# A change to a kernel

A Trainium2 kernel in raw Bass for eight cores. Each change is traced through the code before it is run; then its result is given, and at the end why.

## The inputs

From the reference program:

~~~python
D_MODEL = 1024
BATCH = 1
SEQ = 1024
DEPTH = 1
DEC_BATCH = 8
DEC_SEQ = 1
PAST_LEN = 8192
PAGE_SIZE = 128
MIX_WIDTH = D_MODEL
MLSTM_WIDTH = MIX_WIDTH // 2
N_MLSTM_HEADS = 4
MLSTM_HEAD_DIM = MLSTM_WIDTH // N_MLSTM_HEADS
POOL_WIDTH = MIX_WIDTH - MLSTM_WIDTH
POOL_WINDOWS = (2, 4, 8, 16)
N_POOL_GROUPS = len(POOL_WINDOWS)
POOL_GROUP_DIM = POOL_WIDTH // N_POOL_GROUPS
POOL_BUF = max(POOL_WINDOWS) - 1
D_FF = -(-8 * D_MODEL // (3 * 256)) * 256
CHUNK = 128
IN_COLS = 4 * MLSTM_WIDTH + 2 * N_MLSTM_HEADS + POOL_WIDTH
EPS = 1e-6
kernel_name = "hymba_mlstm_multiscale_pool_decoder_step"
_drawn_inputs = setup_inputs
def setup_inputs(seed: int = 0) -> dict:
    key = jax.random.key(seed)
    ks = jax.random.split(key, 20)
    H, dh = N_MLSTM_HEADS, MLSTM_HEAD_DIM
    nrm = jax.random.normal
    f32 = jnp.float32
    b_i = 0.1 * nrm(ks[6], (DEPTH, H), f32)
    b_f = 3.0 + 0.5 * nrm(ks[7], (DEPTH, H), f32)
    return {
        "x_prompt": nrm(ks[0], (BATCH, SEQ, D_MODEL), f32),
        "x_sample": nrm(ks[1], (DEC_BATCH, DEC_SEQ, D_MODEL), f32),
        "state_mlstm_C": 0.05 * nrm(ks[2], (DEPTH, DEC_BATCH, H, dh, dh), f32),
        "state_mlstm_n": 0.5 * nrm(ks[3], (DEPTH, DEC_BATCH, H, dh), f32),
        "state_mlstm_m": nrm(ks[4], (DEPTH, DEC_BATCH, H), f32),
        "state_pool_buf": nrm(ks[5], (DEPTH, DEC_BATCH, POOL_BUF, POOL_WIDTH), f32),
        "g_mix": 1.0 + 0.05 * nrm(ks[8], (DEPTH, D_MODEL), f32),
        "w_in": nrm(ks[9], (DEPTH, D_MODEL, IN_COLS), f32) * D_MODEL ** -0.5,
        "b_gate": jnp.concatenate([b_i, b_f], axis=-1),
        "g_head": 1.0 + 0.05 * nrm(ks[10], (DEPTH, MLSTM_WIDTH), f32),
        "w_pool": nrm(ks[11], (DEPTH, N_POOL_GROUPS, POOL_GROUP_DIM, POOL_GROUP_DIM), f32) * POOL_GROUP_DIM ** -0.5,
        "pool_scale": 1.0 + 0.1 * nrm(ks[12], (DEPTH, POOL_WIDTH), f32),
        "w_out": nrm(ks[13], (DEPTH, MIX_WIDTH, D_MODEL), f32) * MIX_WIDTH ** -0.5,
        "g_ffn": 1.0 + 0.05 * nrm(ks[14], (DEPTH, D_MODEL), f32),
        "w_gate": nrm(ks[15], (DEPTH, D_MODEL, D_FF), f32) * D_MODEL ** -0.5,
        "w_up": nrm(ks[16], (DEPTH, D_MODEL, D_FF), f32) * D_MODEL ** -0.5,
        "w_down": nrm(ks[17], (DEPTH, D_FF, D_MODEL), f32) * D_FF ** -0.5,
        "g_final": 1.0 + 0.05 * nrm(ks[18], (D_MODEL,), f32),
    }
def setup_inputs(seed=0):
    import zlib
    import numpy as np
    out = dict(_drawn_inputs(seed))
    spreads = {}
    factors = {'g_head': 3.222}
    for name, (base, spread) in spreads.items():
        noise = np.random.default_rng([zlib.crc32(name.encode()), seed]).standard_normal(out[name].shape)
        drawn = base * np.exp(spread * noise) if base else spread * noise
        out[name] = __import__('jax').numpy.asarray(drawn.astype(out[name].dtype))
    for name, factor in factors.items():
        out[name] = (out[name] * factor).astype(out[name].dtype)
    return out
~~~

## The kernel

This version passes the check below. Parts that the changes do not touch are left out, as marked.

~~~python
from contextlib import ExitStack
import numpy as np
import concourse.bass as bass
import concourse.mybir as mybir
F32 = mybir.dt.float32
F32R = mybir.dt.float32r
ACT = mybir.ActivationFunctionType
ALU = mybir.AluOpType
AX = mybir.AxisListType
NCORES = 8
P = 128
T, D = 1024, 1024
KT = D // P
H = G = 4
W = H * P
BUF = 15
WINDOWS = (2, 4, 8, 16)
FT = 2816 // P
# ... lines 19 to 21 left out
E = BUF + P + 1
N = P + 1
C0 = E - N
SAMPLE = N - 1
CHUNK = slice(0, P)
EPS = 1e-6
# ... lines 28 to 33 left out
    out, at = {}, 0
# ... lines 35 to 39 left out
CONST, NCONST = spans(CONST_COLS)
J_KV, J_Q = 0, KT
J_U = J_Q + H
J_O = J_U + G
# ... lines 44 to 56 stand in the diff
UNITS = 4 * H
STEPS = {
    "pool_set": "ones_set*2 half_set rows_zeroed first_lo*4 ubuf_first own_xn_lo",
    "pool_second": "v_tok_one s_decayed win1 win2 win3 win4 h_rstd s_rstd",
# ... lines 61 to 67 stand in the diff
    "dve_decode_gates": "s_f s_m s_args*3 s_diag",
    "dve_chunk": "v_by_tok s_k_out k_by_channel cols_out s_bc state_before exponent gend_out q_scaled weighed wv_out",
# ... lines 70 to 81 stand in the diff
    def inp(name, shape):
        return nc.dram_tensor(name, shape, F32, kind="ExternalInput").ap()
    def outp(name, shape):
        return nc.dram_tensor(name, shape, F32, kind="ExternalOutput").ap()
    x_own_d = inp("x_own", [P, KT, E])
    x_hist_d = inp("x_hist", [HT, P, KT, P])
    x_rows_d = inp("x_rows", [HT, P, D])
    vecs_d = inp("vecs", [P, NVEC])
    consts_d = inp("consts", [P, NCONST])
    w_kv_d = inp("w_kv", [KT, P, KV])
    w_g_d = inp("w_g", [P, KT, 2 * H])
    w_quo_d = inp("w_quo", [3 * H, P, KT, P])
# ... lines 94 to 102 stand in the diff
    C_s_d = outp("C_s", [P, H, P])
    n_s_d = outp("n_s", [P, H])
    m_s_d = outp("m_s", [H, 1])
    buf_s_d = outp("buf_s", [P, G, BUF])
    rows_d = nc.dram_tensor("rows_between", [H, 2, P], F32).ap()
    base = nc.sbuf_base + (-nc.sbuf_base) % 32
    at = [base]
    def place(name, shape, dt=F32):
        size = 4
        for n in shape[1:]:
            size *= n
        t = nc.alloc_sbuf_tensor_at(name, shape, dt, offset=at[0])
        at[0] += size + (-size) % 32
        return t
    vecs = place("vecs_sb", [P, NVEC])
    consts = place("consts_sb", [P, NCONST])
    ones = place("ones", [P, P])
    eps = place("eps", [P, 1])
    warm = place("warm", [P, 1])
    half = place("half", [P, H])
    x_own = place("x_own_sb", [P, KT, E])
# ... lines 124 to 150 left out
    m_row = place("m_row", [H, P])
    ib_row = place("ib_row", [H, P])
    em_row = place("em_row", [H, P])
# ... lines 154 to 159 stand in the diff
    s_bc = place("s_bc", [P, 3, H])
    s_col = place("s_col", [P, 12, H])
    ubuf = place("ubuf", [P, G, BUF + 1])
# ... lines 163 to 170 left out
    k_hist = place("k_hist", [P, HT, W])
    v_hist = place("v_hist", [P, HT, H, P + 1])
    sq = place("sq", [P, KT * E])
    assert at[0] <= nc.sbuf_top, (at[0], nc.sbuf_top)
    at[0] = kv_at
# ... lines 176 to 188 stand in the diff
    C_s = place("C_s_sb", [P, H, P])
    rg_all = nc.alloc_sbuf_tensor_at("rg_all", [P, H, 2, P], F32, offset=at[0])
    sum_a = place("sum_a", [P, G, E])
    sum_b = place("sum_b", [P, G, E])
    means = place("means", [P, G, N])
    mix = place("mix", [P, KT, N])
    xn2 = place("xn2", [P, KT, N])
    gu = place("gu", [P, 2, 2, N])
# ... lines 197 to 215 stand in the diff
    def vec(name, n=None):
        c = vecs[:, VEC[name]]
        return c if n is None else c[:, n:n + 1]
    def rows(name, first, n):
        return vecs[first:first + n, VEC[name]]
    ident = consts[:, CONST["ident"]]
    before = consts[:, CONST["before"]]
# ... lines 223 to 228 left out
    with ExitStack() as ctx:
        def sem(name):
            return ctx.enter_context(nc.semaphore(name))
        ps = ctx.enter_context(nc.psum_tensor("ps", [P, 8, 512], F32))
        ev, step_value = {}, {}
        for stage, names in STEPS.items():
            counter, value = sem(stage), 0
# ... lines 236 to 240 left out
        def at(name, nth=0):
            return ev[name], step_value[name][nth - 1]
        vecs_in, consts_in, x_own_in, wg_in, C_in = (sem(n) for n in ("vecs_in", "consts_in", "x_own_in", "wg_in", "C_in"))
        xh_in = [sem(f"xh_in{i}") for i in range(3)]
        first_in = [[sem(f"first_in{j}_{i}") for i in range(len(FIRST_K))] for j in range(2)]
        ring_in = [sem(f"ring_in{i}") for i in range(NSLOT)]
        half_in = sem("half_in")
        stored = sem("stored")
        rows_out, rows_in = sem("rows_written"), sem("rows_in")
        xh_hi, xh_lo, row_ssq = (sem(n) for n in ("xh_hi", "xh_lo", "row_ssq"))
        rows_at = [sem(f"row_in{i}") for i in range(2)]
        w_hi, w_lo = sem("w_hi"), sem("w_lo")
        kv_done, g_evac, k_evac, v_evac, wv_pool, wv_dve = (sem(n) for n in (
# ... lines 254 to 265 stand in the diff
            if j < J_POOL:
                return unit_done, U_Q + j - J_Q + 1
            if j == J_POOL:
# ... lines 269 to 287 stand in the diff
        def fill(j):
            if j < J_MORE:
                return j // NRING + 1
            rounds, i = divmod(NRING + j - J_MORE, NSLOT)
            return rounds + (J_MORE // NRING if i < NRING else 1)
        def chunk_in(j):
            return ring_in[slot(j)], 16 * fill(j)
        def raw_chunk(j):
            return slots[slot(j)][:, 0:KV if j < J_Q else chunk_dims(j) * P]
        def own_values(t):
            return t.rearrange("p (a c) -> p a c", a=2)[:, :, 0:W // 2]
        def by_tile(t):
            return t.rearrange("p h j -> p j h")
        def hist_bank(j):
            return 3 * (j % 2)
# ... lines 303 to 308 stand in the diff
            return UNIT_BANK[n]
        def unit_cols(n):
            return E if U_U <= n < U_O else N
        def own(n):
            return x_own[:, n, C0:E]
        K_BANK, V_BANK, WORK_BANK = 3, 4, 2
        UNIT_BANK = (5,) + (4, 3) * (U_POOL // 2 - 1) + (4, 7, 2, 3, 4)
        GU_BANK = (0, 2, 4)
        OUT_BANK = (7, 2, 3, 4) * 2
# ... lines 318 to 320 left out
        GATES_AT = 4
        ROWS_IN = (0, 1) * (HT // 2 - 1) + (0, 1, 1)
        OWN_BREAKS = (3, 5, 6)
# ... lines 324 to 330 stand in the diff
            def load_hist(j):
                if j >= 3:
                    sp.wait_ge(xh_lo, j - 2)
                ks = slice(REST_K if j < 2 else 0, KT)
                sp.dma_start(xh_raw[:, j % 3, ks], x_hist_d[j, :, ks]).then_inc(xh_in[j % 3], 16)
            def load_first(j, piece):
                ks = slice(*FIRST_K[piece])
                sp.dma_start(xh_raw[:, j, ks], x_hist_d[j, :, ks]).then_inc(first_in[j][piece], 16)
            def load_rows(j):
                if j == 1:
                    sp.wait_ge(*at("own_ssq"))
                elif j:
                    sp.wait_ge(row_ssq, j if j == HT - 1 else j - 1)
                sp.dma_start(x_rows[ROWS_IN[j]], x_rows_d[j]).then_inc(rows_at[ROWS_IN[j]], 16)
            def source(j):
                if j < J_Q:
                    return w_kv_d[j]
                if j < J_POOL:
                    return w_quo_d[j - J_Q].rearrange("p k n -> p (k n)")
                if j == J_POOL:
# ... lines 351 to 361 stand in the diff
                    for phase_end in FIRST_MORE[j]:
                        sp.wait_ge(*phase_end)
                elif before_ >= 0 and not J_MORE <= j < J_MORE + sum(NMORE):
                    sp.wait_ge(*chunk_used(before_))
                sp.dma_start(raw_chunk(j), source(j)).then_inc(ring_in[slot(j)], 16)
            n_out = [0]
            def store(dst, src):
                sp.dma_start(dst, src).then_inc(stored, 16)
                n_out[0] += 16
            load_first(0, 0)
            sp.dma_start(vecs[:], vecs_d).then_inc(vecs_in, 16)
# ... lines 373 to 383 left out
            sp.dma_start(wg_raw[:], w_g_d).then_inc(wg_in, 16)
            sp.dma_start(x_own[:], x_own_d).then_inc(x_own_in, 16)
            sp.dma_start(consts[:], consts_d).then_inc(consts_in, 16)
# ... lines 387 to 394 left out
            sp.wait_ge(kv_done, HT + 1)
            sp.dma_start(C_s[:], C_d).then_inc(C_in, 16)
            for j in range(J_MORE, J_POOL + NSLOT):
                load_chunk(j)
            sp.wait_ge(*at("state_after"))
            store(C_end_d, C_st[:])
            with nc.allow_non_contiguous_dma(reason="a few words per row"):
                sp.wait_ge(*at("m_scan"))
                store(m_end_d, m_row[:, P - 1:P])
                sp.wait_ge(unit_evac, U_O)
                store(u_end_d, u_fm[:, :, P:P + BUF])
                sp.wait_ge(*at("s_m"))
                store(m_s_d, s_row[:, 1:2])
                sp.wait_ge(*at("ubuf_first"))
                sp.wait_ge(*at("ubuf_last"))
                store(buf_s_d, ubuf[:, :, 1:BUF + 1])
                sp.wait_ge(*at("s_n"))
                store(n_s_d, s_col[:, 2, :])
# ... lines 413 to 423 stand in the diff
            pool.memset(eps[:], EPS).then_inc(ev["ones_set"], 1)
            pool.memset(ones[:], 1.0).then_inc(ev["ones_set"], 1)
            pool.memset(half[:], -0.5).then_inc(ev["half_set"], 1)
            pool.memset(wg_row[:].bitcast(F32), 0.0).then_inc(ev["rows_zeroed"], 1)
            def hist_lo(j):
                pool.wait_ge(xh_hi, j + 1)
                ks = slice(REST_K if j < 2 else 0, KT)
                pool.tensor_tensor(xh_mov[j % 3][:, 1, ks], xh_raw[:, j % 3, ks], xh_mov[j % 3][:, 0, ks].bitcast(F32),
                                   ALU.subtract).then_inc(xh_lo, 1)
# ... lines 433 to 440 left out
            pool.tensor_copy(ubuf[:, :, 0:BUF], vec("buf").rearrange("p (g t) -> p g t", g=G)).then_inc(ev["ubuf_first"], 1)
# ... lines 442 to 475 left out
            def add_squares(made, total, added):
                for n in range(1, KT - 1):
                    pool.wait_ge(made, n + 1)
                    if n > 1:
# ... lines 480 to 486 stand in the diff
                parts = (slice(0, W), slice(W, KV)) if j == 0 else (slice(0, KV),)
                for cols_ in parts:
                    if cols_ == parts[-1]:
                        act.wait_ge(*chunk_in(j))
                    act.activation(kv_hi[:, j, cols_], raw_chunk(j)[:, cols_], ACT.Copy, scale=vec("g_mix", j)).then_inc(w_hi, 1)
            def hist_hi(j):
# ... lines 493 to 495 left out
                ks = slice(REST_K if j < 2 else 0, KT)
                act.activation(xh_mov[j % 3][:, 0, ks], xh_raw[:, j % 3, ks], ACT.Copy).then_inc(xh_hi, 1)
            def first_hi(j, piece):
                act.wait_ge(first_in[j][piece], 16)
                ks = slice(*FIRST_K[piece])
                act.activation(xh_mov[j][:, 0, ks], xh_raw[:, j, ks], ACT.Copy).then_inc(ev["first_hi"], 1)
            def row_squares(j):
                act.wait_ge(rows_at[ROWS_IN[j]], 16 * ROWS_IN[:j + 1].count(ROWS_IN[j]))
                act.activation(x_rows[ROWS_IN[j]], x_rows[ROWS_IN[j]], ACT.Square, accum_out=hist_ssq[:, j:j + 1]).then_inc(row_ssq, 1)
            def hist_keys(j):
                act.wait_ge(kv_done, j + 1)
                act.activation(k_hist[:, j], ps[:, hist_bank(j), :], ACT.Copy).then_inc(k_evac, 1)
            act.dma_start(raw_chunk(0)[:, 0:W], w_kv_d[0, :, 0:W]).then_inc(half_in, 16)
            act.dma_start(raw_chunk(0)[:, W:KV], w_kv_d[0, :, W:KV]).then_inc(ring_in[0], 16)
            act.wait_ge(*at("ones_set"))
            act.activation(warm[:], eps[:], ACT.Sqrt).then_inc(ev["tables"], 1)
# ... lines 512 to 571 left out
            act.activation(gabs[:], gabs[:], ACT.Exp, scale=-1.0).then_inc(ev["f_exp"], 1)
            act.wait_ge(*at("f_exp"))
            act.activation(gabs[:], gabs[:], ACT.Ln, bias=ones[:, 0:1]).then_inc(ev["f_ln"], 1)
# ... lines 575 to 577 left out
            act.activation(rg_row[:, 1, :], rg_row[:, 0, :], ACT.Exp, bias=top[:, 1:2]).then_inc(ev["g_row"], 1)
            act.activation(em_row[:], m_row[:], ACT.Exp, scale=-1.0).then_inc(ev["em_row"], 1)
            act.wait_ge(kv_done, HT + 1)
            act.wait_ge(*at("g_row"))
# ... lines 582 to 592 left out
            act.activation(h_sq[:], h_tok[:], ACT.Square).then_inc(ev["h_squared"], 1)
            for n in range(U_O, U_POOL):
                act.wait_ge(unit_done, n + 1)
                act.activation(o_fm[:, n - U_O, :], ps[:, unit_bank(n), 0:N], ACT.Sigmoid).then_inc(o_evac, 1)
            for n in range(U_POOL, UNITS):
                act.wait_ge(unit_done, n + 1)
                act.activation(mix[:, H + n - U_POOL, :], ps[:, unit_bank(n), 0:N], ACT.Copy, scale=vec("pool_scale", n - U_POOL))\
                   .then_inc(pool_evac, 1)
            for n in range(KT):
# ... lines 602 to 624 stand in the diff
                for i, cols_ in enumerate((slice(0, W), slice(W, KV)) if j == 0 else (slice(0, KV),)):
                    dve.wait_ge(w_hi, i + 1 if j == 0 else j + 2)
                    dve.scalar_tensor_tensor(out=kv_lo[:, j, cols_], in0=raw_chunk(j)[:, cols_], scalar=vec("g_mix", j),
                                             in1=kv_hi[:, j, cols_].bitcast(F32), op0=ALU.mult, op1=ALU.subtract)\
# ... lines 629 to 632 left out
            def across(row, n):
                p, t = row.shape
                return row.rearrange("p (a t) -> p a t", a=1).to_broadcast([p, n, t])
            def unit(n):
                bank = ps[:, unit_bank(n), 0:unit_cols(n)]
                dve.wait_ge(unit_done, n + 1)
                if n < U_U:
                    ins = dve.tensor_copy(q_fm[:, n - U_Q, :], bank)
                else:
                    ins = dve.tensor_copy(u_fm[:, n - U_U, :], bank)
                ins.then_inc(unit_evac, 1)
            def hist_gates(j):
                dve.wait_ge(kv_done, j + 1)
                dve.tensor_copy(ghist[:, j, :].rearrange("p (a h) -> p a h", a=2), hist_vg(j)[:, :, W // 2:VG]).then_inc(g_evac, 1)
            def hist_values(j):
                dve.wait_ge(kv_done, j + 1)
                dve.tensor_copy(v_hist[:, j, :, 0:P].rearrange("p (a h) t -> p a h t", a=2),
                                hist_vg(j)[:, :, 0:W // 2].rearrange("p a (h t) -> p a h t", t=P)).then_inc(v_evac, 1)
            def sample_product(k):
                xs = hn[:, k, E - 1:E]
                if k == 0:
                    dve.wait_ge(*at("own_hn"))
                    dve.wait_ge(*at("own_xn_lo"))
                    ins = dve.tensor_scalar(s_acc[:], raw_chunk(k), xs, None, ALU.mult)
                else:
                    dve.wait_ge(s_added, k)
                    ins = dve.scalar_tensor_tensor(out=s_acc[:], in0=raw_chunk(k), scalar=xs, in1=s_acc[:], op0=ALU.mult,
# ... lines 660 to 800 left out
            for h in range(H):
                ins = dve.scalar_tensor_tensor(out=wt[:, h, :], in0=rg_all[:, h, 0, :], scalar=cols[:, 0, h:h + 1],
# ... lines 803 to 866 left out
            dve.tensor_tensor(C_s[:], C_s[:], s_kv[:], ALU.add).then_inc(ev["s_C"], 1)
# ... lines 868 to 873 left out
            dve.reciprocal(s_col[:, 5, :], s_col[:, 4, :]).then_inc(ev["s_den_inv"], 1)
# ... lines 875 to 882 left out
            dve.tensor_tensor(o_fm[:], o_fm[:], along(vec("g_head"), N), ALU.mult).then_inc(ev["o_gated"], 1)
            dve.wait_ge(*at("outer_own"))
            for h in range(H):
                ins = dve.scalar_tensor_tensor(out=C_st[:, h, :], in0=C_st[:, h, :], scalar=small[:, 5, h:h + 1],
                                               in1=nv[:, h // 2, h % 2, :], op0=ALU.mult, op1=ALU.add)
            ins.then_inc(ev["state_after"], 1)
            dve.wait_ge(*at("s_ssq"))
            dve.tensor_scalar(s_col[:, 8, :], ps[:, 6, 0:H], 1.0 / P, EPS, ALU.mult, ALU.add).then_inc(ev["s_mean"], 1)
            dve.wait_ge(*at("h_turned"))
# ... lines 892 to 895 left out
            dve.tensor_tensor(s_col[:, 10, :], s_col[:, 6, :], s_col[:, 9, :], ALU.mult).then_inc(ev["s_hn"], 1)
            dve.wait_ge(*at("s_hn"))
            dve.tensor_tensor(mix[:, 0:H, SAMPLE], s_col[:, 10, :], o_fm[:, :, SAMPLE], ALU.mult).then_inc(ev["s_mixed"], 1)
# ... lines 899 to 926 stand in the diff
                w = weights(j)
                for i, k in enumerate(ks):
                    ins = pe.matmul(out, w[:, i, :], mov(k), start=begin and i == 0, stop=end and i == len(ks) - 1)
                return ins
            def own_gates():
# ... lines 932 to 934 left out
                for k in range(KT):
                    ins = pe.matmul(out, wg_row[:, k, :], xn_mov[:, k], start=k == 0, stop=k == KT - 1)
                ins.then_inc(ev["gates_done"], 1)
# ... lines 938 to 946 left out
            def own_unit(n):
# ... lines 948 to 952 left out
                pe.wait_ge(*chunk_in(j))
                if n == U_Q:
                    pe.wait_ge(*at("own_hn"))
                plain(ps[:, unit_bank(n), 0:c], j, lambda k: hn[:, k, E - c:E], range(KT)).then_inc(unit_done, 1)
            def tokens(j, x, k):
                return xn_mov[:, k, x, CHUNK] if j == HT else xh_mov[j % 3][:, x, k, :]
# ... lines 959 to 966 left out
            def kv_tokens(tiles, ks, begin=True, end=True):
                terms = ((0, kv_hi), (1, kv_hi), (0, kv_lo))
                for i, k in enumerate(ks):
                    first, last = begin and i == 0, end and i == len(ks) - 1
                    if tiles == (0, 1) and k == 0:
                        order = [(j, x, w) for x, w in terms for j in tiles]
                    else:
                        order = [(j, x, w) for j in tiles for x, w in terms]
                    for j, x, w in order:
# ... lines 976 to 994 left out
                        for part, (out, c) in enumerate(kv_parts(j)):
                            if j == 0 and k == 0 and not x and part < 2:
                                pe.wait_ge(w_lo if w is kv_lo else w_hi, part + 1)
                            ins = pe.matmul(out, tokens(j, x, k), c(w[:, k]), start=first and head, stop=last and w is kv_lo)
# ... lines 999 to 1034 left out
            for h in range(H):
                ins = pe.matmul(ps[:, 6, h:h + 1], s_acc[:, h * P:(h + 1) * P], ones[:, 0:1], start=True, stop=True)
# ... lines 1037 to 1040 left out
            for h in range(H):
                ins = pe.transpose(ps[:, WORK_BANK, h * P:(h + 1) * P], k_tok[:, h, :], ident)
# ... lines 1043 to 1047 left out
            for q, row in enumerate((ib_row, em_row)):
                ins = pe.transpose(ps[:, 6, q * H:(q + 1) * H], row[:], ident[0:H, 0:H])
# ... lines 1050 to 1060 left out
            for h in range(H):
                for j in range(HT):
                    ins = pe.matmul(nv[:, h // 2, h % 2, :], k_hist[:, j, h * P:(h + 1) * P], v_hist[:, j, h, :],
# ... lines 1064 to 1067 left out
            for h in range(H):
                ins = pe.matmul(ps[:, 7, h * P:(h + 1) * P], k_fm[:, h, CHUNK], q_fm[:, h, CHUNK], start=True, stop=True)
# ... lines 1070 to 1077 left out
            for h in range(H):
                pe.matmul(nv[:, h // 2, h % 2, :], pt[:, h, :], v_tok[:, h, :], start=True, stop=False)
                ins = pe.matmul(nv[:, h // 2, h % 2, :], qg[:, h, :], C_st[:, h, :], start=False, stop=True)
# ... lines 1081 to 1085 left out
            for h in range(H):
                ins = pe.matmul(nv[:, h // 2, h % 2, :], k_tok[:, h, :], wv[:, h, :], start=True, stop=True)
# ... lines 1088 to 1097 left out
            for h in range(H):
                ins = pe.matmul(ps[:, 6, h:h + 1], C_s[:, h, :], q_fm[:, h, SAMPLE:SAMPLE + 1], start=True, stop=True)
# ... lines 1100 to 1102 left out
            for h in range(H):
                ins = pe.transpose(ps[:, 5, h * P:(h + 1) * P], h_tok[:, h, :], ident)
# ... lines 1105 to 1117 left out
            pe.matmul(ps[:, 6, 0:H], ones[:], s_col[:, 7, :], start=True, stop=True).then_inc(ev["s_ssq"], 1)
            def out_half(n, ks, begin, end):
                w = weights(J_OUT + n)
                for k in ks:
                    if n == 0 and k >= H:
                        pe.wait_ge(pool_evac, k - H + 1)
                    ins = pe.matmul(ps[:, OUT_BANK[n], 0:N], w[:, k, :], mix[:, k, :], start=begin and k == ks[0],
                                    stop=end and k == ks[-1])
                return ins
            for n in range(4):
                pe.wait_ge(*chunk_in(J_OUT + n))
# ... lines 1129 to 1131 left out
            for n in range(4):
                out_half(n, range(H), False, True).then_inc(out_done, 1)
            for n in range(4, KT):
                pe.wait_ge(*chunk_in(J_OUT + n))
                pe.wait_ge(resid, n - 3)
                out_half(n, range(KT), True, True).then_inc(out_done, 1)
            def sum_of_squares(total, made, added):
                pe.wait_ge(added, KT - 2)
                pe.matmul(ps[:, 6, 0:N], ones[:], total[:], start=True, stop=False)
# ... lines 1141 to 1155 stand in the diff
                        pe.wait_ge(x_gained, KT)
# ... lines 1157 to 1180 stand in the diff
    from concourse.bass_utils import run_bass_kernel_spmd
    def arr(a):
        return np.asarray(a, dtype=np.float32)
    def by_channel(v):
        return arr(v).reshape(-1, P).T
    def tiles(w):
        w = arr(w)
        return np.ascontiguousarray(w.reshape(w.shape[0] // P, P, w.shape[1] // P, P).transpose(2, 1, 0, 3))
# ... lines 1189 to 1191 left out
    shared = {
        "w_kv": np.concatenate([w[:, W:2 * W], w[:, 2 * W:5 * W // 2], w[:, 4 * W:4 * W + H], w[:, 5 * W // 2:3 * W],
                                w[:, 4 * W + H:u_at]], axis=1).reshape(KT, P, KV),
        "w_g": np.ascontiguousarray(w[:, 4 * W:u_at].reshape(KT, P, 2 * H).transpose(1, 0, 2)),
        "w_quo": np.concatenate([tiles(w[:, 0:W]), tiles(w[:, u_at:]), tiles(w[:, 3 * W:4 * W])]),
# ... lines 1197 to 1203 stand in the diff
    b_row[0:H, 0], b_row[32:32 + H, 0] = bias[0:H], bias[H:]
    i = np.arange(P)
    ident = np.eye(P, dtype=np.float32)
    run = np.ones((H, HT), np.float32)
    run[:, 0] = 0.0
    before = (i[:, None] < i[None, :]).astype(np.float32)
    cap = np.where(i[:, None] <= i[None, :], 0.0, NEG).astype(np.float32)
    in_maps = []
    for c in range(NCORES):
        x_own = np.zeros((E, D), np.float32)
# ... lines 1214 to 1238 left out
        in_maps.append(dict(
            shared,
            x_own=np.ascontiguousarray(x_own.reshape(E, KT, P).transpose(2, 1, 0)),
            x_rows=x_hist.reshape(HT, P, D),
            x_hist=np.ascontiguousarray(x_hist.reshape(HT, P, KT, P).transpose(0, 3, 2, 1)),
            vecs=np.ascontiguousarray(np.concatenate([vec_parts[n] for n, _ in VEC_COLS], axis=1)),
            consts=np.ascontiguousarray(np.concatenate([const_parts[n] for n, _ in CONST_COLS], axis=1)),
# ... lines 1246 to 1255 stand in the diff
    n_prompt = C_end[:, :, P].T[None, None]
    m_prompt = last["m_end"].reshape(1, 1, H)
    buf_prompt = last["u_end"].transpose(2, 1, 0).reshape(1, 1, BUF, W)
    C_sample = np.stack([r["C_s"].transpose(1, 2, 0) for r in res])[None]
# ... lines 1260 to 1262 left out
    return tuple(np.ascontiguousarray(a) for a in (
        y_prompt, y_sample, C_prompt, n_prompt, m_prompt, buf_prompt, C_sample, n_sample, m_sample, buf_sample))
~~~

## The check

Each version is built for the chip and then run in the instruction-level simulator with its race detector on. The run must end, and the outputs must be finite and agree with the reference within bounds. A version can fail by a data race, a semaphore race, a deadlock, NaN or inf, wrong values, a read of memory that it has not written, or a refusal by the build. The simulator fills memory that was never written with NaN and refuses most reads of bytes that still belong to an earlier tile. The race detector takes semaphore waits and drains, with what follows from them, as order. Queue order serves between TensorE's matmuls and transposes, except in the row-tile case below; on another engine it does not order a compute instruction's write after an earlier compute instruction's read, whatever the distance. It also counts as data races, when nothing orders them, two engines on one PSUM bank and 32-partition quadrant, reads included; two matmuls from different row tiles of one tiling mode into one bank and quadrant; and two Pool instructions in which different Q7 cores both read or both write the same 16 partitions, the cores being counted from each operand's start partition. A wait on an engine's compute instruction covers its earlier compute instructions. Most reads of SBUF or PSUM bytes last written under another tensor's name are refused, padding included.

## Change 1, to the kernel above

~~~diff
--- before.py
+++ after.py
@@ -44,13 +44,12 @@
 J_POOL = J_O + H
 J_OUT = J_POOL + 1
 J_GU = J_OUT + KT
-J_DOWN = J_GU + 2 * FT
-DOWN_PARTS = ((0, 8), (8, 16), (16, FT))
-NCH = J_DOWN + len(DOWN_PARTS) * KT
+FFN_CHUNKS = 3
+NCH = J_GU + FFN_CHUNKS * FT
 FIRST_K = ((0, 2), (2, 4))
 REST_K = 4
 NRING = 8
-NMORE = (4, 7, 5)
+NMORE = (4, 3, 5)
 NSLOT = NRING + sum(NMORE)
 J_MORE = J_Q + NRING
 U_Q, U_U, U_O, U_POOL = 0, H, 2 * H, 3 * H
@@ -61,7 +60,7 @@
     "act_norm": "tables first_hi*4 own_sq wg_hi*2 own_std own_xn_hi hist_std",
     "act_gates": "gates_rows row_abs row_exp row_ln f_abs f_exp f_ln hist_w g_row em_row s_exp",
     "act_heads": "k_by_tok w_exp h_squared",
-    "act_roots": "ffn_std roots_loaded y_std",
+    "act_roots": "ffn_std roots_loaded y_squared*2 y_std y_first s_y_std",
     "dve_norm": "wg_scaled own_ssq wg_lo*2 own_rstd own_xn own_hn hist_rstd hist_coef std_out",
     "dve_gates": "rows_out row_sum*2 g_scaled g_bias g_all f_min row_min row_lf hist_lf lf_sum b_scan ib_row hist_e "
                  "hist_total e_max e_top m_start m_diag m_scan e_rel r_row hist_wr",
@@ -70,12 +69,12 @@
     "dve_heads": "den_neg den_max den_inv h_out ubuf_last s_ki s_nf s_n s_nq h_ssq h_mean",
     "dve_pool": "pool_mean*4 s_win*4 s_pool_mean pooled s_kv s_C",
     "dve_decode": "s_den_neg s_den_max s_den_inv h_scaled s_h s_sq o_gated state_after s_mean chunk_mixed s_hn s_mixed",
-    "dve_mix": "ffn_rstd y_rstd",
+    "dve_mix": "ffn_rstd x_normed y_gained*2 y_mean y_rstd s_y s_y_sq s_y_sum y_second s_y_rstd s_y_out",
     "pe_gates": "own_ssq_sum gates_done prefix_done e_turned m_spread",
     "pe_chunk": "s_k_sum k_turned cols_turned s_spread outer_done scored num_done outer_own "
                 "v_spread",
     "pe_decode": "s_den s_num h_turned s_ssq",
-    "pe_norms": "ffn_ssq y_ssq",
+    "pe_norms": "ffn_ssq s_reduced s_y_ssq",
 }
 def trunk_program():
     nc = bass.Bass("TRN2", target_bir_lowering=False)
@@ -94,9 +93,11 @@
     w_pool_d = inp("w_pool", [P, G, P])
     w_out_d = inp("w_out", [KT, P, KT, P])
     w_gu_d = inp("w_gu", [2 * FT, P, KT, P])
-    w_down_d = inp("w_down", [KT, P, FT, P])
+    w_down_d = inp("w_down", [FT, P, D])
+    g_row_d = inp("g_row", [P, D])
     C_d = inp("state_C", [P, H, P])
-    y_d = outp("y", [P, KT, N])
+    y_d = outp("y", [P, D])
+    y_s_d = outp("y_s", [P, KT])
     C_end_d = outp("C_end", [P, H, P + 1])
     m_end_d = outp("m_end", [H, 1])
     u_end_d = outp("u_end", [P, G, BUF])
@@ -154,6 +155,9 @@
     rg_row = place("rg_row", [H, 2, P])
     cols = place("cols", [P, 2, H])
     small = place("small", [P, 8, H])
+    y_part = place("y_part", [P, 5])
+    s_part = place("s_part", [P, 3])
+    s_out = place("s_out", [P, 3, KT])
     hist_ssq = place("hist_ssq", [P, HT])
     s_row = place("s_row", [H, 8])
     s_diag = place("s_diag", [H, 3, H])
@@ -176,13 +180,16 @@
     q_fm = place("q_fm", [P, H, N])
     o_fm = place("o_fm", [P, H, N])
     u_fm = place("u_fm", [P, G, E])
+    acc_s = nc.alloc_sbuf_tensor_at("acc_s", [P, D], F32, offset=at[0])
     wt = place("wt", [P, H, P])
     pt = place("pt", [P, H, P])
     qg = place("qg", [P, H, P])
     k_tok = place("k_tok", [P, H, P])
+    y_tok = nc.alloc_sbuf_tensor_at("y_tok", [P, D], F32, offset=at[0])
     v_tok = place("v_tok", [P, H, P + 1])
     wv = place("wv", [P, H, P + 1])
     C_st = place("C_st", [P, H, P + 1])
+    g_tok = nc.alloc_sbuf_tensor_at("g_tok", [P, D], F32, offset=at[0])
     h_tok = place("h_tok", [P, H, P])
     h_sq = place("h_sq", [P, H, P])
     s_kv = place("s_kv", [P, H, P])
@@ -197,19 +204,21 @@
     more = [place("more_0", [P, NMORE[0], KT * P])]
     assert at[0] <= own_at, (at[0], own_at)
     at[0] = own_at
-    hid_f = place("hid_f", [P, 2, N])
+    wd_hi = place("wd_hi", [P, 3, D], F32R)
+    wd_lo = place("wd_lo", [P, 3, D], F32R)
+    hid_hi = place("hid_hi", [P, 3, P], F32R)
+    hid_lo = place("hid_lo", [P, 3, P], F32R)
+    hid = place("hid", [P, 3, N])
+    prod = place("prod", [P, 2, N])
     sig = place("sig", [P, 2, N])
-    hid = place("hid", [P, FT, N])
     more.append(place("more_1", [P, NMORE[1], KT * P]))
     assert at[0] <= hist_end
     at[0] = hist_end
     sq2 = place("sq2", [P, KT, N])
     rstd2 = place("rstd2", [P, N])
     x_total = place("x_total", [P, N])
-    y_total = place("y_total", [P, N])
     root = place("root", [P, 1])
-    y_g = place("y_g", [P, KT, N])
-    y_out = place("y_out", [P, KT, N])
+    xn2n = place("xn2n", [P, KT, N])
     more.append(place("more_2", [P, NMORE[2], KT * P]))
     assert at[0] <= nc.sbuf_top
     slots = [ring[:, i] for i in range(NRING)] + [m[:, i] for m, n in zip(more, NMORE) for i in range(n)]
@@ -254,12 +263,13 @@
             "kv_done", "g_evac", "k_evac", "v_evac", "wv_pool", "wv_dve"))
         unit_done, s_added, unit_evac, o_evac, pool_evac = (sem(n) for n in (
             "unit_done", "s_added", "unit_evac", "o_evac", "pool_evac"))
-        out_done, resid, x_gained, x_sq, x_added, y_added = (sem(n) for n in (
-            "out_done", "resid", "x_gained", "x_sq", "x_added", "y_added"))
+        out_done, resid, x_gained, x_sq, x_added = (sem(n) for n in (
+            "out_done", "resid", "x_gained", "x_sq", "x_added"))
         gate_done, gu_done, gu_norm, sig_done, gu_prod, hid_done = (sem(n) for n in (
             "gate_done", "gu_done", "gu_norm", "sig_done", "gu_prod", "hid_done"))
-        down_part, down_done, x_final, y_sq, y_gained, y_ready = (sem(n) for n in (
-            "down_part", "down_done", "x_final", "y_sq", "y_gained", "y_ready"))
+        hid_high, hid_split, wd_high, wd_split, s_prod, down_done, half_done = (sem(n) for n in (
+            "hid_high", "hid_split", "wd_high", "wd_split", "s_prod", "down_done", "half_done"))
+        g_tok_in = sem("g_tok_in")
         def chunk_used(j):
             if j < J_Q:
                 return s_added, j + 1
@@ -269,19 +279,11 @@
                 return unit_done, UNITS
             if j < J_GU:
                 return out_done, j - J_OUT + 1
-            if j < J_DOWN:
-                f, up = divmod(j - J_GU, 2)
-                return (gu_done if up else gate_done), f + 1
-            n, part = divmod(j - J_DOWN, len(DOWN_PARTS))
-            if part == len(DOWN_PARTS) - 1:
-                return down_done, n + 1
-            return down_part, (len(DOWN_PARTS) - 1) * n + part + 1
+            f, part = divmod(j - J_GU, FFN_CHUNKS)
+            return (gate_done, gu_done, s_prod)[part], f + 1
         def chunk_dims(j):
             if j == J_POOL:
                 return G
-            if j >= J_DOWN:
-                a, b = DOWN_PARTS[(j - J_DOWN) % len(DOWN_PARTS)]
-                return b - a
             return KT
         def slot(j):
             return j % NRING if j < J_MORE else (NRING + j - J_MORE) % NSLOT
@@ -303,6 +305,8 @@
         def hist_vg(j):
             b = hist_bank(j)
             return ps[:, b + 1:b + 3, 0:VG]
+        def j_down(f):
+            return J_GU + FFN_CHUNKS * f + 2
         def weights(j):
             return raw_chunk(j).rearrange("p (k n) -> p k n", n=P)
         def unit_bank(n):
@@ -324,7 +328,11 @@
         WV_POOL = (0, 1, 2)
         WV_BREAK = 4
         TOTAL_COL = 64
-        DOWN_BANK = (7, 0, 2, 3, 4, 5, 1, 7)
+        Y_BANK = 6
+        S_BANK, S_SSQ_BANK = 2, 3
+        RAW_FROM = 3
+        DOWN_FIRST = 2
+        S_BEFORE = 4
         block = ctx.enter_context(nc.Block())
         @block.sync
         def _(sp):
@@ -351,11 +359,10 @@
                     return w_pool_d.rearrange("p g n -> p (g n)")
                 if j < J_GU:
                     return w_out_d[j - J_OUT].rearrange("p k n -> p (k n)")
-                if j < J_DOWN:
-                    return w_gu_d[j - J_GU].rearrange("p k n -> p (k n)")
-                n, part = divmod(j - J_DOWN, len(DOWN_PARTS))
-                a, b = DOWN_PARTS[part]
-                return w_down_d[n, :, a:b, :].rearrange("p k n -> p (k n)")
+                f, part = divmod(j - J_GU, FFN_CHUNKS)
+                if part == 2:
+                    return w_down_d[f]
+                return w_gu_d[2 * f + part].rearrange("p k n -> p (k n)")
             def load_chunk(j):
                 before_ = j - (NRING if j < J_MORE else NSLOT)
                 if j in FIRST_MORE:
@@ -413,11 +420,16 @@
             sp.wait_ge(*at("s_C"))
             store(C_s_d, C_s[:])
             for j in range(J_POOL + NSLOT, NCH):
+                if j == NCH - FFN_CHUNKS:
+                    sp.wait_ge(*at("h_turned"))
+                    sp.dma_start(g_tok[:], g_row_d).then_inc(g_tok_in, 16)
                 load_chunk(j)
-            for part in range(2):
-                sp.wait_ge(y_ready, part + 1)
-                ks = slice(part * KT // 2, (part + 1) * KT // 2)
-                store(y_d[:, ks], y_out[:, ks])
+            sp.wait_ge(*at("y_second"))
+            store(y_d[:, D // 2:], y_tok[:, D // 2:])
+            sp.wait_ge(*at("y_first"))
+            store(y_d[:, 0:D // 2], y_tok[:, 0:D // 2])
+            sp.wait_ge(*at("s_y_out"))
+            store(y_s_d, s_out[:, 2, :])
             sp.wait_ge(stored, n_out[0])
         @block.gpsimd
         def _(pool):
@@ -480,7 +492,6 @@
                         pool.wait_ge(added, n - 1)
                     pool.tensor_tensor(total[:], sq2[:, 0, :] if n == 1 else total[:], sq2[:, n, :], ALU.add).then_inc(added, 1)
             add_squares(x_sq, x_total, x_added)
-            add_squares(y_sq, y_total, y_added)
         @block.scalar
         def _(act):
             def hi(j):
@@ -602,23 +613,42 @@
                 act.wait_ge(resid, n + 1)
                 act.activation(xn2[:, n, :], own(n), ACT.Copy, scale=vec("g_ffn", n)).then_inc(x_gained, 1)
                 act.activation(sq2[:, n, :], own(n), ACT.Square).then_inc(x_sq, 1)
+            def wd_high_part(f):
+                act.wait_ge(*chunk_in(j_down(f)))
+                if f >= 3:
+                    act.wait_ge(down_done, f - 2)
+                act.activation(wd_hi[:, f % 3, :], raw_chunk(j_down(f)), ACT.Copy).then_inc(wd_high, 1)
+            wd_high_part(0)
+            wd_high_part(1)
             act.wait_ge(*at("ffn_ssq"))
             act.activation(rstd2[:], ps[:, 6, 0:N], ACT.Sqrt, bias=eps[:], scale=1.0 / D).then_inc(ev["ffn_std"], 1)
             for f in range(FT):
-                act.wait_ge(gu_norm, f + 1)
                 if f >= 2:
                     act.wait_ge(hid_done, f - 1)
-                act.activation(sig[:, f % 2, :], gu[:, f % 2, 0, :], ACT.Sigmoid).then_inc(sig_done, 1)
-            for n in range(KT):
-                if n == 0:
-                    act.activation(root[:], eps[:], ACT.Sqrt).then_inc(ev["roots_loaded"], 1)
-                    act.wait_ge(x_added, KT - 2)
-                    act.wait_ge(*at("ffn_ssq"))
-                act.wait_ge(x_final, n + 1)
-                act.activation(sq2[:, n, :], own(n), ACT.Square).then_inc(y_sq, 1)
-                act.activation(y_g[:, n, :], own(n), ACT.Copy, scale=vec("g_final", n)).then_inc(y_gained, 1)
-            act.wait_ge(*at("y_ssq"))
-            act.activation(rstd2[:], ps[:, 6, 0:N], ACT.Sqrt, bias=eps[:], scale=1.0 / D).then_inc(ev["y_std"], 1)
+                if f < RAW_FROM:
+                    act.wait_ge(gu_norm, f + 1)
+                    act.activation(sig[:, f % 2, :], gu[:, f % 2, 0, :], ACT.Sigmoid).then_inc(sig_done, 1)
+                else:
+                    act.wait_ge(gate_done, f + 1)
+                    act.activation(sig[:, f % 2, :], ps[:, GU_BANK[f % 3], 0:N], ACT.Sigmoid).then_inc(sig_done, 1)
+                act.wait_ge(hid_done, f + 1)
+                if f >= 3:
+                    act.wait_ge(down_done, f - 2)
+                act.activation(hid_hi[:, f % 3, :], hid[:, f % 3, CHUNK], ACT.Copy).then_inc(hid_high, 1)
+                if f + 2 < FT:
+                    wd_high_part(f + 2)
+            act.activation(root[:], eps[:], ACT.Sqrt).then_inc(ev["roots_loaded"], 1)
+            for i in range(2):
+                act.wait_ge(half_done, i + 1)
+                act.activation(xn2n[:].rearrange("p k t -> p (k t)")[:, i * W:(i + 1) * W], ps[:, Y_BANK + i, :], ACT.Square,
+                               accum_out=y_part[:, i:i + 1]).then_inc(ev["y_squared"], 1)
+            act.wait_ge(*at("y_mean"))
+            act.wait_ge(*at("y_squared", 2))
+            act.activation(y_part[:, 3:4], y_part[:, 1:2], ACT.Sqrt, bias=y_part[:, 2:3], scale=1.0 / D).then_inc(ev["y_std"], 1)
+            act.wait_ge(*at("y_rstd"))
+            act.activation(y_tok[:, 0:W], y_tok[:, 0:W], ACT.Copy, scale=y_part[:, 4:5]).then_inc(ev["y_first"], 1)
+            act.wait_ge(*at("s_y_ssq"))
+            act.activation(s_part[:, 1:2], ps[:, S_SSQ_BANK, 0:1], ACT.Sqrt, bias=eps[:], scale=1.0 / D).then_inc(ev["s_y_std"], 1)
         @block.vector
         def _(dve):
             def lo(j):
@@ -899,28 +929,77 @@
             for n in range(KT):
                 dve.wait_ge(out_done, n + 1)
                 dve.tensor_tensor(own(n), ps[:, OUT_BANK[n], 0:N], own(n), ALU.add).then_inc(resid, 1)
+            def wd_low_part(f):
+                dve.wait_ge(wd_high, f + 1)
+                if f >= 3:
+                    dve.wait_ge(down_done, f - 2)
+                dve.tensor_tensor(wd_lo[:, f % 3, :], raw_chunk(j_down(f)), wd_hi[:, f % 3, :].bitcast(F32), ALU.subtract)\
+                   .then_inc(wd_split, 1)
+            def sample_part(f):
+                dve.wait_ge(hid_done, f + 1)
+                h_s = hid[:, f % 3, SAMPLE:SAMPLE + 1]
+                if f == 0:
+                    ins = dve.tensor_scalar(acc_s[:], raw_chunk(j_down(f)), h_s, None, ALU.mult)
+                else:
+                    dve.wait_ge(s_prod, f)
+                    ins = dve.scalar_tensor_tensor(out=acc_s[:], in0=raw_chunk(j_down(f)), scalar=h_s, in1=acc_s[:],
+                                                   op0=ALU.mult, op1=ALU.add)
+                ins.then_inc(s_prod, 1)
+            wd_low_part(0)
+            wd_low_part(1)
             dve.wait_ge(*at("ffn_std"))
             dve.reciprocal(rstd2[:], rstd2[:]).then_inc(ev["ffn_rstd"], 1)
             dve.wait_ge(*at("ffn_rstd"))
             for f in range(FT):
                 b, s = GU_BANK[f % 3], f % 2
-                dve.wait_ge(gu_done, f + 1)
-                dve.tensor_tensor(gu[:, s], ps[:, b:b + 2, 0:N], across(rstd2[:], 2), ALU.mult).then_inc(gu_norm, 1)
-                dve.wait_ge(gu_norm, f + 1)
-                dve.tensor_tensor(hid_f[:, s, :], gu[:, s, 0, :], gu[:, s, 1, :], ALU.mult).then_inc(gu_prod, 1)
+                if f < RAW_FROM:
+                    dve.wait_ge(gu_done, f + 1)
+                    dve.tensor_tensor(gu[:, s], ps[:, b:b + 2, 0:N], across(rstd2[:], 2), ALU.mult).then_inc(gu_norm, 1)
+                    dve.wait_ge(gu_norm, f + 1)
+                    dve.tensor_tensor(prod[:, s, :], gu[:, s, 0, :], gu[:, s, 1, :], ALU.mult).then_inc(gu_prod, 1)
+                else:
+                    dve.wait_ge(sig_done, f + 1)
+                    dve.tensor_tensor(prod[:, s, :], ps[:, b, 0:N], sig[:, s, :], ALU.mult).then_inc(gu_prod, 1)
                 dve.wait_ge(gu_prod, f + 1)
-                dve.wait_ge(sig_done, f + 1)
-                dve.tensor_tensor(hid[:, f, :], hid_f[:, s, :], sig[:, s, :], ALU.mult).then_inc(hid_done, 1)
-            for n in range(KT):
-                dve.wait_ge(down_done, n + 1)
-                dve.tensor_tensor(own(n), ps[:, DOWN_BANK[n], 0:N], own(n), ALU.add).then_inc(x_final, 1)
+                if f < RAW_FROM:
+                    dve.wait_ge(sig_done, f + 1)
+                    dve.tensor_tensor(hid[:, f % 3, :], prod[:, s, :], sig[:, s, :], ALU.mult).then_inc(hid_done, 1)
+                else:
+                    dve.wait_ge(gu_done, f + 1)
+                    dve.tensor_tensor(hid[:, f % 3, :], ps[:, b + 1, 0:N], prod[:, s, :], ALU.mult).then_inc(hid_done, 1)
+                if f == 0:
+                    dve.tensor_tensor(xn2n[:], xn2[:], across(rstd2[:], KT), ALU.mult).then_inc(ev["x_normed"], 1)
+                dve.wait_ge(hid_high, f + 1)
+                if f >= 3:
+                    dve.wait_ge(down_done, f - 2)
+                dve.tensor_tensor(hid_lo[:, f % 3, :], hid[:, f % 3, CHUNK], hid_hi[:, f % 3, :].bitcast(F32), ALU.subtract)\
+                   .then_inc(hid_split, 1)
+                sample_part(f)
+                if f + 2 < FT:
+                    wd_low_part(f + 2)
+            dve.wait_ge(g_tok_in, 16)
+            for i in range(2):
+                dve.wait_ge(half_done, i + 1)
+                dve.tensor_tensor(y_tok[:, i * W:(i + 1) * W], ps[:, Y_BANK + i, :], g_tok[:, i * W:(i + 1) * W], ALU.mult)\
+                   .then_inc(ev["y_gained"], 1)
+                if i == 0:
+                    dve.wait_ge(*at("y_squared", 1))
+                    dve.tensor_scalar(y_part[:, 2:3], y_part[:, 0:1], 1.0 / D, EPS, ALU.mult, ALU.add).then_inc(ev["y_mean"], 1)
             dve.wait_ge(*at("y_std"))
-            dve.reciprocal(rstd2[:], rstd2[:]).then_inc(ev["y_rstd"], 1)
+            dve.reciprocal(y_part[:, 4:5], y_part[:, 3:4]).then_inc(ev["y_rstd"], 1)
+            dve.wait_ge(*at("s_reduced"))
+            dve.tensor_tensor(s_out[:, 0, :], ps[:, S_BANK, 0:KT], x_own[:, :, E - 1], ALU.add).then_inc(ev["s_y"], 1)
+            dve.wait_ge(*at("s_y"))
+            dve.tensor_tensor(s_out[:, 1, :], s_out[:, 0, :], s_out[:, 0, :], ALU.mult).then_inc(ev["s_y_sq"], 1)
+            dve.wait_ge(*at("s_y_sq"))
+            dve.tensor_reduce(s_part[:, 0:1], s_out[:, 1, :], AX.X, ALU.add).then_inc(ev["s_y_sum"], 1)
             dve.wait_ge(*at("y_rstd"))
-            dve.wait_ge(y_gained, KT)
-            for part in range(2):
-                ks = slice(part * KT // 2, (part + 1) * KT // 2)
-                dve.tensor_tensor(y_out[:, ks], y_g[:, ks], across(rstd2[:], KT // 2), ALU.mult).then_inc(y_ready, 1)
+            dve.tensor_scalar(y_tok[:, W:], y_tok[:, W:], y_part[:, 4:5], None, ALU.mult).then_inc(ev["y_second"], 1)
+            dve.wait_ge(*at("s_y_std"))
+            dve.reciprocal(s_part[:, 2:3], s_part[:, 1:2]).then_inc(ev["s_y_rstd"], 1)
+            dve.wait_ge(*at("s_y_rstd"))
+            dve.scalar_tensor_tensor(out=s_out[:, 2, :], in0=s_out[:, 0, :], scalar=s_part[:, 2:3], in1=vec("g_final"),
+                                     op0=ALU.mult, op1=ALU.mult).then_inc(ev["s_y_out"], 1)
         @block.tensor
         def _(pe):
             def plain(out, j, mov, ks, begin=True, end=True):
@@ -1141,15 +1220,42 @@
                 pe.wait_ge(made, KT)
                 return pe.matmul(ps[:, 6, 0:N], ones[:], sq2[:, KT - 1, :], start=False, stop=True)
             pe.wait_ge(*at("s_mean"))
+            def down(f):
+                pe.wait_ge(hid_split, f + 1)
+                pe.wait_ge(wd_split, f + 1)
+                if f == 0:
+                    pe.wait_ge(*at("ffn_std"))
+                terms = ((hid_hi, wd_hi), (hid_hi, wd_lo), (hid_lo, wd_hi))
+                if f == FT - 1:
+                    order = [(t, i) for i in range(2) for t in terms]
+                else:
+                    order = [(t, i) for t in terms for i in range(2)]
+                for (h, w), i in order:
+                    first, last = f == 0 and (h, w) == terms[0], f == FT - 1 and (h, w) == terms[-1]
+                    ins = pe.matmul(ps[:, Y_BANK + i, :], h[:, f % 3, :], w[:, f % 3, i * W:(i + 1) * W], start=first, stop=last)
+                    if last:
+                        ins.then_inc(half_done, 1)
+                if f < FT - 1:
+                    ins.then_inc(down_done, 1)
+            def residual():
+                for n in range(KT):
+                    pe.matmul(ps[:, Y_BANK + n // H, n % H * P:(n % H + 1) * P], own(n)[:, CHUNK], ident, start=False, stop=False)
+            def sample_sums(ns):
+                for n in ns:
+                    ins = pe.matmul(ps[:, S_BANK, n:n + 1], acc_s[:, n * P:(n + 1) * P], ones[:, 0:1], start=True, stop=True)
+                return ins
             for f in range(FT):
+                x_in = xn2n if f >= RAW_FROM else xn2
                 for up in range(2):
-                    j = J_GU + 2 * f + up
+                    j = J_GU + FFN_CHUNKS * f + up
                     pe.wait_ge(*chunk_in(j))
                     if up == 0:
                         if f >= 3:
-                            pe.wait_ge(gu_norm, f - 2)
+                            pe.wait_ge(hid_done, f - 2)
                         elif f:
                             pe.wait_ge(resid, KT)
+                        if f == RAW_FROM:
+                            pe.wait_ge(*at("x_normed"))
                     if f == 0 and up == 0:
                         pe.wait_ge(x_gained, KT - 1)
                         plain(ps[:, GU_BANK[0], 0:N], j, lambda k: xn2[:, k, :], range(KT - 1), end=False)
@@ -1157,24 +1263,23 @@
                         pe.matmul(ps[:, GU_BANK[0], 0:N], weights(j)[:, KT - 1, :], xn2[:, KT - 1, :], start=False, stop=True)\
                           .then_inc(gate_done, 1)
                         continue
-                    plain(ps[:, GU_BANK[f % 3] + up, 0:N], j, lambda k: xn2[:, k, :], range(KT))\
+                    plain(ps[:, GU_BANK[f % 3] + up, 0:N], j, lambda k: x_in[:, k, :], range(KT))\
                         .then_inc(gu_done if up else gate_done, 1)
                     if f == 0:
                         sum_of_squares(x_total, x_sq, x_added).then_inc(ev["ffn_ssq"], 1)
-            for n in range(KT):
-                for part, (a, b) in enumerate(DOWN_PARTS):
-                    j = J_DOWN + len(DOWN_PARTS) * n + part
-                    pe.wait_ge(*chunk_in(j))
-                    if part == 0 and DOWN_BANK[n] in DOWN_BANK[:n]:
-                        pe.wait_ge(x_final, DOWN_BANK.index(DOWN_BANK[n]) + 1)
-                    out, w = ps[:, DOWN_BANK[n], 0:N], weights(j)
-                    for f in range(a, b):
-                        if n == 0:
-                            pe.wait_ge(hid_done, f + 1)
-                        ins = pe.matmul(out, w[:, f - a, :], hid[:, f, :], start=f == 0, stop=f == FT - 1)
-                    ins.then_inc(down_done if b == FT else down_part, 1)
-            pe.wait_ge(*at("ffn_std"))
-            sum_of_squares(y_total, y_sq, y_added).then_inc(ev["y_ssq"], 1)
+                if f == DOWN_FIRST:
+                    down(0)
+                if f >= DOWN_FIRST and f < FT - 1:
+                    down(f - 1)
+            residual()
+            down(FT - 2)
+            pe.wait_ge(s_prod, FT)
+            pe.wait_ge(hid_done, FT)
+            sample_sums(range(0, S_BEFORE))
+            down(FT - 1)
+            sample_sums(range(S_BEFORE, KT)).then_inc(ev["s_reduced"], 1)
+            pe.wait_ge(*at("s_y_sum"))
+            pe.matmul(ps[:, S_SSQ_BANK, 0:1], ones[:], s_part[:, 0:1], start=True, stop=True).then_inc(ev["s_y_ssq"], 1)
     return nc
 def kernel(x_prompt, x_sample, state_mlstm_C, state_mlstm_n, state_mlstm_m, state_pool_buf, g_mix, w_in, b_gate, g_head,
            w_pool, pool_scale, w_out, g_ffn, w_gate, w_up, w_down, g_final):
@@ -1197,7 +1302,8 @@
         "w_pool": np.ascontiguousarray(arr(w_pool)[0].transpose(1, 0, 2)),
         "w_out": tiles(w_out[0]),
         "w_gu": np.ascontiguousarray(np.stack([tiles(w_gate[0]), tiles(w_up[0])], axis=1).reshape(2 * FT, P, KT, P)),
-        "w_down": tiles(w_down[0]),
+        "w_down": np.ascontiguousarray(arr(w_down)[0].reshape(FT, P, D)),
+        "g_row": np.ascontiguousarray(np.broadcast_to(arr(g_final).reshape(1, D), (P, D))),
     }
     bias = arr(b_gate)[0]
     b_row = np.zeros((P, 1), np.float32)
@@ -1246,10 +1352,8 @@
             state_C=np.ascontiguousarray(arr(state_mlstm_C)[0, c].transpose(2, 0, 1)),
         ))
     res = run_bass_kernel_spmd(trunk_program(), in_maps, core_ids=list(range(NCORES))).results
-    def tokens(c):
-        return res[c]["y"].transpose(2, 1, 0).reshape(N, D)
-    y_prompt = np.concatenate([tokens(c)[CHUNK] for c in range(NCORES)])[None]
-    y_sample = np.stack([tokens(c)[SAMPLE] for c in range(NCORES)])[:, None]
+    y_prompt = np.concatenate([res[c]["y"] for c in range(NCORES)])[None]
+    y_sample = np.stack([res[c]["y_s"].T.reshape(D) for c in range(NCORES)])[:, None]
     last = res[NCORES - 1]
     C_end = last["C_end"]
     C_prompt = C_end[:, :, 0:P].transpose(1, 2, 0)[None, None]
~~~

### Trace

1. The diff, in order.
 - Chunk constants: three chunks per FFN trip (gate, up, down), NCH = 29 + 66 = 95; NMORE (4, 3, 5), so NSLOT = 20.
 - STEPS: new stages for the output norm and the sample row.
 - DRAM: `w_down` becomes [FT, P, D]; `g_row` is new; `y` is token-major; `y_s` is new.
 - SBUF: `y_part`, `s_part`, `s_out`; aliases `acc_s` (over `wt`, `pt`), `y_tok` (over `v_tok`, `wv`), `g_tok` (over `h_tok`, `h_sq`); rings of three for `wd_hi`, `wd_lo`, `hid_hi`, `hid_lo`, `hid`; `prod`; `xn2n`.
 - Semaphores: the split, product and half counters; `chunk_used` and `chunk_dims`.
 - PSUM constants: Y_BANK 6 (banks 6 and 7), S_BANK 2, S_SSQ_BANK 3.
 - SP: `source`, the `g_tok` load, the final stores.
 - Pool: the second `add_squares` is removed.
 - ACT, DVE, PE: FFN loop, down projection and output norm rewritten.
 - Host: weight layouts and result gathering.

2. Slots and fills. J_Q = 8, J_MORE = 16, J_POOL = 20, J_GU = 29. `slot(28)` = (8 + 12) % 20 = 0, and `before_` = 8, which used ring slot 0. `fill(28)` is 1 + 2 = 3, after chunks 0 and 8. The first loop loads 16..39, the second 40..94. Chunk 51 waits for `chunk_used(31)` = (s_prod, 1). `sample_part(0)` follows `wd_low_part(0)` on DVE, which waited for `wd_high`, so that wait covers all three readers of the raw chunk. The keys of `FIRST_MORE` are in left-out lines.

3. Space and aliases. `acc_s` takes 4096 bytes, exactly `wt` plus `pt`. `v_tok` and `wv` are 2080 each after padding, 4160 in all, against 4096 for `y_tok`. `g_tok` takes exactly `h_tok` plus `h_sq`. The `own_at` block becomes 24576 + 3072 + 1568 + 1056 + 1056 + 12288 = 43616 bytes, against 1056 + 1056 + 11360 + 28672 = 42144 before. `hist_end` is not printed, so the growth of 1472 cannot be compared with its limit. The last block shrinks. Each alias is first written under its own name: `acc_s` by the `tensor_scalar` at f = 0, `g_tok` by the DMA, `y_tok` by `y_gained`.

4. Do the FFN trips deadlock? At f = 0, PE raises gate_done 1 and gu_done 1 and sums the squares. ACT makes `wd_hi` 0 and 1 from chunks 31 and 34, both within the first load loop, then `ffn_std`. DVE normalises, ACT takes the sigmoid, DVE raises hid_done 1, ACT raises `hid_high`, DVE raises `hid_split`. At the end of ACT's trip 1, `wd_high_part(3)` waits for down_done 1; PE gives it in trip 2 after gate and up of f = 2, which need only `resid` and chunks. In a middle trip f = 10, ACT's `wd_high_part(12)` waits for down_done 10, which is `down(9)` in PE's trip 10; that needs hid_split 10 and wd_split 10, both raised by then. In the last trips `wd_high_part(21)` waits for down_done 19, from `down(18)` in PE's trip 19. `down(20)` and `down(21)` follow the loop. No cycle.

5. Are the rings of three overwritten too early? ACT writes `wd_hi[f % 3]` after `act.wait_ge(down_done, f - 2)`, that is, after `down(f - 3)`, which itself waited for `wd_split`, so DVE's read is covered too. `hid_hi` and `hid_lo` have the same wait, with `hid_split` covering DVE's read of `hid_hi`. For DVE's rewrite of `hid[f % 3]`, queue order does not serve, but `sample_part(f - 1)` waited for s_prod f - 1, which covers trip f - 2 and earlier; ACT's read was waited for through `hid_high`. `prod[f % 2]` is covered by the wait for hid_done f in `sample_part(f - 1)`. `sig` is covered by hid_done f - 1.

6. Banks in the FFN loop. GU_BANK gives pairs 0/1, 2/3, 4/5. From f = 3, ACT reads the gate bank after gate_done, while PE writes the up bank, which is another bank. DVE reads the gate bank only after `sig_done`, so there ACT and DVE are ordered. PE returns to the pair after `hid_done, f - 2`, behind both readers. `down(0)` writes 6 and 7 after `ffn_std` has read bank 6, and `resid, KT` has released bank 7. Closed.

7. Accumulation in banks 6 and 7. `start` is true only for f = 0 and the first term, once per bank over all 512 columns. `residual()` adds x through `ident` with `start=False`. In the last trip the order is half by half, each half ending with `ins.then_inc(half_done, 1)`. Values agree: tokens are rows, and the residual plus three split terms land in the right columns. The sample sums use bank 2 after hid_done FT and s_prod FT; each is a closed group in its own column.

8. Output norm: who reads bank 6 after half_done 1? ACT has
 `act.wait_ge(half_done, i + 1)` and then `act.activation(xn2n..., ps[:, Y_BANK + i, :], ACT.Square, ...)`.
 DVE has
 `dve.wait_ge(half_done, i + 1)` and then `dve.tensor_tensor(y_tok[...], ps[:, Y_BANK + i, :], g_tok[...], ALU.mult)`.
 At i = 0 both read bank 6 on all 128 partitions, released by the same increment. Does another wait order them? DVE's `dve.wait_ge(*at("y_squared", 1))` comes after its bank 6 read, and guards `y_mean`. ACT has no wait for `y_gained`; its `y_mean` wait comes after both squares. DVE's `g_tok_in` wait concerns only SP's DMA. ACT's `roots_loaded` is earlier in its own queue. So the bank 6 reads have no order in either direction.

9. Bank 7 at i = 1: DVE has waited for y_squared 1, which covers only ACT's bank 6 square, and half_done 2. ACT's second square has waited only for half_done 2. This pair is unordered too. The Trainium skill's PSUM page says that two engines on one bank and quadrant collide even when both only read, ScalarE against VectorE included, and that colliding readers mostly get wrong data. The stated detector counts it as a data race.

10. The remaining tail. `y_std` takes sqrt(ssq1/D + ssq0/D + EPS), with `y_mean` as its bias; `y_first` waits for `y_rstd`, which DVE issues after `y_gained`. The sample chain s_y, square, sum, PE broadcast in bank 3, root, reciprocal has a wait at each link. `xn2n` as scratch is safe, because half_done follows PE's last read. The stores wait for `y_second`, `y_first` and `s_y_out`. Host shapes match. No further fault.

11. Weighing. The chunk ring, split rings, accumulation and wait graph close. The space in the `own_at` block and `FIRST_MORE` rest on unprinted lines and show no fault. Ranked first are the two unordered pairs of reads of banks 6 and 7 by ACT and DVE; on the first pair both engines are released by the same `half_done` value and no wait on any path separates them. The forecast is a data race by PSUM bank conflict, met at the output norm.

Verdict before the run: it fails with a data race (chance of passing: 5 in 100).

### Result

The version failed with a data race.

~~~text
PsumBankConflict: PSUM bank conflict (core 0): DVE READ(ps) and the earlier Activation READ(ps) both use PSUM bank 6, partitions 0-31, and nothing orders them: the earlier instruction is Activation instruction #155 and engine DVE is only synchronized with Activation instructions through #153.
Prior Instruction I-807 : ACT Activation out=[dt.float32@xn2n_137_set:[[1032, 128], [1, 512]], dt.float32@y_part_81_set:[[5, 128], [1, 1]]] in=[dt.float32@ps_set+3072:[[4096, 128], [1, 512]], 0, 1, 0] func=ActivationFunctionType.Square  update:S[act_roots]++1
Current Instruction I-1412 : DVE TensorTensor out=[dt.float32@y_tok_108_set:[[1024, 128], [1, 512]]] in=[dt.float32@ps_set+3072:[[4096, 128], [1, 512]], dt.float32@g_tok_112_set:[[1024, 128], [1, 512]]] op=AluOpType.mult  update:S[dve_mix]++1
~~~

## Trying a fix

Steps 8 and 9 found it: Activation #155 is the `Square` on bank 6, while DVE is synchronized only through #153. The repair must put each `y_gained` read behind its `y_squared`, in bank 7 as well; the existing wait only has to move up.

~~~diff
--- before.py
+++ after.py
@@ -981,8 +981,8 @@
             for i in range(2):
                 dve.wait_ge(half_done, i + 1)
+                dve.wait_ge(*at("y_squared", i + 1))
                 dve.tensor_tensor(y_tok[:, i * W:(i + 1) * W], ps[:, Y_BANK + i, :], g_tok[:, i * W:(i + 1) * W], ALU.mult)\
                    .then_inc(ev["y_gained"], 1)
                 if i == 0:
-                    dve.wait_ge(*at("y_squared", 1))
                     dve.tensor_scalar(y_part[:, 2:3], y_part[:, 0:1], 1.0 / D, EPS, ALU.mult, ALU.add).then_inc(ev["y_mean"], 1)
             dve.wait_ge(*at("y_std"))
~~~

DVE now reads banks 6 and 7 only after ACT has squared the same bank. ACT needs only `half_done` for its two squares and waits for `y_mean` after both, so no cycle arises. `y_mean` is listed fifth in `dve_mix` but issued fourth; its wait then ends at the second `y_gained`, which is later yet reachable. No space or total changes. The remaining risk is a fault in the tail that the conflict hid. Chance of passing: 92 in 100.

The patched version passed the check.

The run confirms that both bank orders suffice for the check and that the tail runs to correct outputs; the version was not run on a chip. The existing wait did not only move up: it now runs for both halves, with `i + 1`, since moving it with the value 1 alone would have left bank 7 unordered. The patch cures the fault, and gives up only the overlap of the ACT and DVE reads of one bank. The `half_done` wait before the new one is now redundant. The late count of `y_mean` stays: its place in `STEPS` makes ACT wait for the second `y_gained`.

## Why change 1 failed

The deciding rule, from the message, the stated check and the PSUM page, is that two engines on one bank and quadrant need an order even when both only read. Before the change DVE alone read the down projection's banks, and ACT squared `own(n)` from SBUF after `x_final`.

A chip would likely be harmed too. The page reports status 1004 for such a pair. Both readers start from one increment, so overlap is likely, but this was not run on a chip.

The trace in hindsight. Step 8 decided it, and its account of the waits holds.

Recounted: 43616 and 42144 bytes, a growth of 1472; `slot(28)` 0 and `fill(28)` 3; down_done 10 from `down(9)` and 19 from `down(18)`.

Step 9's bank 7 pair is not in the message, but the same missing order shows in the code; the patched version orders it by `y_squared` with `i + 1`. The `FIRST_MORE` keys of step 2 and the `own_at` limit of step 3 rest on left-out lines. The failing run already settles the space doubt, since the program was built, past its assertion on `hist_end`, and simulated as far as the output norm.

To carry over. When a change lets ScalarE and VectorE both read the same PSUM bank and 32-partition quadrant after one matmul increment, check that one read waits, directly or through other waits, for the other engine's read to complete before it starts; a wait placed after the read, for the result, does not order the reads.
